# A change to a kernel

A Trainium2 kernel in raw Bass. Each change is traced through the code before it is run; then its result is given, and at the end why.

## The inputs

From the reference program:

~~~python
D_MODEL = 1024
BATCH = 1
SEQ = 512
DEPTH = 1
NSA_HEADS = 8
NSA_KV_GROUPS = 2
NSA_HEAD_DIM = 64
CMP_LEN = 32
CMP_STRIDE = 16
CMP_HIDDEN = 256
SEL_BLOCK = 64
SEL_TOPK = 16
WINDOW = 512
MLA_HEADS = 8
MLA_NOPE = 64
MLA_ROPE = 32
MLA_V = 64
MLA_Q_RANK = 384
MLA_KV_RANK = 256
ROPE_THETA = 10000.0
D_FF = 4 * D_MODEL
Q_BLOCK = 128
EPS = 1e-6
FORCE_BONUS = 1000.0
NSA_HG = NSA_HEADS // NSA_KV_GROUPS
NSA_Q_DIM = NSA_HEADS * NSA_HEAD_DIM
NSA_KV_DIM = NSA_KV_GROUPS * NSA_HEAD_DIM
IN_SPLITS = (NSA_Q_DIM, NSA_KV_DIM, NSA_KV_DIM, NSA_KV_DIM, NSA_KV_DIM, NSA_KV_DIM, NSA_KV_DIM,
             3 * NSA_HEADS, MLA_Q_RANK, MLA_KV_RANK, MLA_ROPE, D_MODEL, D_MODEL)
IN_DIM = sum(IN_SPLITS)
MIX_WIDTH = D_MODEL
M_HEADS = 4
M_HEAD_DIM = (MIX_WIDTH // 2) // M_HEADS
M_WIDTH = M_HEADS * M_HEAD_DIM
CONV_WIDTH = 4
CHUNK = 64
D_HEADS = 4
D_HEAD_DIM = (MIX_WIDTH // 2) // (2 * D_HEADS)
D_WIDTH = D_HEADS * 2 * D_HEAD_DIM
P_HEADS = 8
N_KEYS = 128
P_TOPK = 16
def setup_inputs(seed=0):
    out = dict(first_inputs(seed))
    for name, value in second_inputs(seed + 1).items():
        if name != "x":
            out[name + "_2"] = value
    return out
def setup_inputs(seed=0):
    import zlib
    import numpy as np
    out = dict(_drawn_inputs(seed))
    spreads = {}
    factors = {'b_ada': 3.286,
     'g_mix': 4.855,
     'pe_ck': 8.0,
     'w_ck1': 2.669,
     'pe_cv': 6.224,
     'g_cq': 8.0,
     'g_ckv': 8.0,
     'ada_b_2': 3.416,
     'norm1_g_2': 8.0,
     'conv_b_2': 25.184,
     'mlstm_norm_g_2': 8.0,
     'lambda_q1_2': 3.866,
     'lambda_k1_2': 3.61,
     'lambda_q2_2': 4.738,
     'lambda_k2_2': 4.072,
     'diff_norm_g_2': 8.0,
     'norm2_g_2': 8.0,
     'peer_w_query_2': 3.432,
     'peer_sub_keys_2': 3.425,
     'peer_u_2': 3.867,
     'peer_v_2': 3.453,
     'final_g_2': 8.416}
    for name, (base, spread) in spreads.items():
        noise = np.random.default_rng([zlib.crc32(name.encode()), seed]).standard_normal(out[name].shape)
        drawn = base * np.exp(spread * noise) if base else spread * noise
        out[name] = __import__('jax').numpy.asarray(drawn.astype(out[name].dtype))
    for name, factor in factors.items():
        out[name] = (out[name] * factor).astype(out[name].dtype)
    return out
~~~

## The kernel

This version passes the check below. Parts that the changes do not touch are left out, as marked.

~~~python
from contextlib import ExitStack
import numpy as np
import concourse.bass as bass
from concourse import mybir
ALU = mybir.AluOpType
ACT = mybir.ActivationFunctionType
AXX = mybir.AxisListType.X
F32 = mybir.dt.float32
U32 = mybir.dt.uint32
P = 128
D = 1024
S = 512
T = S // P
# ... lines 14 to 48 left out
for _n in range(NPICK):
    _s = slot_of(_n)
    PREVIOUS[_n] = _seen.get(_s)
    TURN[_n] = 0 if PREVIOUS[_n] is None else TURN[PREVIOUS[_n]] + 1
    _seen[_s] = _n
    PE_BEFORE[_n + 1] = PE_BEFORE[_n] + on_pe(_n)
    DVE_BEFORE[_n + 1] = DVE_BEFORE[_n] + (not on_pe(_n))
# ... lines 56 to 62 stand in the diff
]
BLOCK0, MM0, EV0, MM_THROUGH = {}, {}, {}, []
_b = _m = _e = 0
for _name, _blocks in STREAM:
    BLOCK0[_name], MM0[_name], EV0[_name] = _b, _m, _e
    for _mm, _ev in _blocks:
        _b, _m, _e = _b + 1, _m + _mm, _e + _ev
# ... lines 70 to 79 left out
CONSTS = [("ident", 128), ("mask", 512), ("rope", 512), ("sel", 512), ("iota", 16), ("quad", 4)]
# ... lines 81 to 92 left out
def build(nc, ap, out):
    with ExitStack() as ctx:
        def sb(name, shape, dt=F32):
            return ctx.enter_context(nc.sbuf_tensor(name, shape, dt))
        def sem(name):
            return ctx.enter_context(nc.semaphore(name))
# ... lines 99 to 112 left out
        arena = sb("arena", [P, ARENA])
        def area(kib, *dims, parts=P):
            n = int(np.prod(dims))
            o = int(kib * 256)
            assert o + n <= ARENA, (kib, dims)
            a = arena[0:parts, o:o + n]
            if len(dims) == 2:
                return a.rearrange("p (a b) -> p a b", a=dims[0])
            if len(dims) == 3:
                return a.rearrange("p (a b c) -> p a b c", a=dims[0], b=dims[1])
            return a
        def prow(name, a=0, b=None, rows=slice(0, P)):
            w = dict(PARAMS)[name]
            return prm[rows, PCOL[name] + a:PCOL[name] + (w if b is None else b)]
        def const(name, rows=slice(0, P)):
            return cst[rows, CCOL[name]:CCOL[name] + dict(CONSTS)[name]]
        ident = const("ident")
        mask = const("mask")
        zT = area(0, 14, S)
        vtok = area(28, T, 256)
        qm = area(72, 8, S)
        km = area(0, 8, S)
        vm = area(64, T, S)
        alibi = area(72, 8, S)
# ... lines 137 to 142 stand in the diff
        otmp = area(122, S)
        probN, probM = area(12, 4, S), area(16, 4, S)
        soft = area(108, 6, S)
        probT2 = area(75, 3, S)
        cqT = area(64, 3, S)
        ckvT = zT[:, 11:13, :]
        rt = area(118, 2, S)
# ... lines 150 to 157 left out
        gT = area(32, 16, S)
# ... lines 159 to 199 left out
        def small(a, n, rows=slice(0, P)):
# ... lines 201 to 213 left out
        ssf = small(84, 4)
        prm_loaded, x_loaded, cst_loaded = sem("params_loaded"), sem("x_loaded"), sem("consts_loaded")
        ready = sem("constants_ready")
        w_loaded = [sem("w_loaded0"), sem("w_loaded1")]
        mm_done = sem("mm_done")
        evac = sem("evac")
        tables = sem("tables_loaded")
        ada_loaded = [sem("ada_loaded0"), sem("ada_loaded1")]
        ada_first = [sem(f"ada_first{n}") for n in range(4)]
        ada_summed, ada_taken = sem("ada_summed"), sem("ada_taken")
        stage_done = sem("stage_done")
        act_own = sem("act_own")
        dve_own = sem("dve_own")
        nrm_sq, nrm_mm, nrm_ms, nrm_rt, nrm_inv, nrm_spread, nrm_h, nrm_sh = (
            sem(n) for n in ("nrm_sq", "nrm_mm", "nrm_ms", "nrm_rt", "nrm_inv", "nrm_spread", "nrm_h", "nrm_shifted"))
        stored = sem("stored")
        class Own:
            def __init__(self, eng, s):
                self.eng, self.s, self.n = eng, s, 0
            def __call__(self, ins):
                self.n += 1
                ins.then_inc(self.s, 1)
                self.eng.wait_ge(self.s, self.n)
            def mark(self, ins):
                self.n += 1
                ins.then_inc(self.s, 1)
            def wait(self):
                self.eng.wait_ge(self.s, self.n)
        fences = {}
        def fence(eng, name):
            k = fences[name] = fences.get(name, 0) + 1
            eng.drain().then_inc(stage_done, 1)
            eng.wait_ge(stage_done, 3 * k)
        def tile(i):
            return slice(i * P, (i + 1) * P)
        def bank(b, n=512, rows=slice(0, P)):
            return PS[rows, b, 0:n]
        def block_arrived(pe, n):
            pe.wait_ge(w_loaded[n % 2], 16 * (n // 2 + 1))
        def norm_act(act, name, src, n, dst=None, shift=None, ready=None, second=None):
            b, k = NORM0[name]
            i = 0
            for c in range(n):
                if ready is not None:
                    ready(c)
                for gain in (1.0,) if second is None else (1.0, second(c)):
                    if b + i >= 2:
                        act.wait_ge(nrm_mm, b + i - 1)
                    act.activation(sq[:, i % 2, :], src(c), ACT.Square, scale=gain).then_inc(nrm_sq, 1)
# ... lines 263 to 266 left out
            if shift is not None:
                for c in range(n):
                    act.wait_ge(nrm_h, b + c + 1)
                    act.activation(dst(c), dst(c), ACT.Identity, bias=shift(c)).then_inc(nrm_sh, 1)
# ... lines 271 to 283 left out
        def norm_after(pe, name, j):
# ... lines 285 to 287 left out
            elif j >= 2:
                norm_pe_chunk(pe, name, j - 2, KD)
        def norm_spread_pe(pe, name, b=2, part=0, nth=0):
            pe.wait_ge(nrm_inv, ROOTS_BEFORE[name] + nth + 1)
            for q in range(4):
                ins = pe.matmul(PS[:, b, tile(q)], const("quad")[:, q:q + 1].to_broadcast([P, P]), stat[:, tile(part)],
# ... lines 294 to 297 left out
        def norm_inverse(dve, name, n):
# ... lines 299 to 302 left out
            dve.tensor_scalar(stat[:, 0:P], bank(7, P), 1.0 / (n * P), EPS, ALU.mult, ALU.add).then_inc(nrm_ms, 1)
            dve.wait_ge(nrm_rt, k + 1)
            dve.reciprocal(stat[:, 0:P], stat[:, 0:P]).then_inc(nrm_inv, 1)
        def norm_apply(dve, name, src, n, dst, gain):
            dve.wait_ge(nrm_spread, ROOTS_BEFORE[name] + 1)
            for c in range(n):
                dve.scalar_tensor_tensor(out=dst(c), in0=src(c), scalar=gain(c), in1=bank(2),
                                         op0=ALU.mult, op1=ALU.mult).then_inc(nrm_h, 1)
        def norm_dve(dve, name, src, n, dst, gain):
            norm_inverse(dve, name, n)
            norm_apply(dve, name, src, n, dst, gain)
# ... lines 314 to 321 left out
        def ada_sum(dve, own, n, vec):
# ... lines 323 to 331 left out
            for k in range(1, KD):
                ins = dve.scalar_tensor_tensor(out=total, in0=w[:, k, :], scalar=vec(k), in1=total,
                                               op0=ALU.mult, op1=ALU.add)
# ... lines 335 to 343 left out
        def ada_bias(dve, own, dst, n0, n1, bias):
            dve.wait_ge(ada_taken, n1)
            o, w = ada_column(n0), 4 * (n1 - n0)
            c = slice(o % 48, o % 48 + w)
            own(dve.tensor_tensor(dst[:, c], PS[:, ada_bank(n0), o:o + w], bias[:, c], ALU.add))
        def chunk_pe(pe, name, j, lhs, rhs, dst=None, n=512, pre=None):
            if EV0[name] + j >= 2:
                pe.wait_ge(evac, EV0[name] + j - 1)
            o = bank(j % 2, n) if dst is None else dst
            for a, (l, r) in enumerate(zip(lhs, rhs)):
                if pre is not None:
                    pre(a)
                ins = pe.matmul(o, l, r, start=(a == 0), stop=(a == len(lhs) - 1))
            ins.then_inc(mm_done, 1)
# ... lines 358 to 368 left out
        def layer_pe_loop(pe, name, nblk, kc, act_in, n=512, pre=None):
            per = BLK // kc // P
            with pe.Fori(0, nblk // 2) as i:
                for s in range(2):
                    pe.wait_ge(w_loaded[s], i * 16 + 16 * (BLOCK0[name] // 2 + 1))
                    w = ring[s][:, :].rearrange("p (k m) -> p k m", k=kc)
                    for m in range(per):
                        j = s * per + m
                        pe.wait_ge(evac, i * (2 * per) + EV0[name] + j - 1)
# ... lines 378 to 382 left out
                        ins.then_inc(mm_done, 1)
        class Attention:
            def __init__(self, name, units, kind, probT):
# ... lines 386 to 388 left out
                self.weighed = sem(f"{name}_weighed")
# ... lines 390 to 399 left out
            def pe(self, pe):
                U = self.units
                for u in range(len(U) + 10):
                    if u < len(U):
                        if u >= 2:
                            pe.wait_ge(self.weighed, u - 1)
# ... lines 406 to 409 left out
                    if 0 <= v < len(U):
                        pe.wait_ge(self.weighed if self.kind == "mlstm" else self.exped, v + 1)
# ... lines 412 to 438 left out
            def act(self, act):
                U = self.units
                for u in range(len(U) + 10):
                    if u - 9 in self.last and self.out_act is not None:
                        t = U[u - 9]["tile"]
                        act.wait_ge(self.tok_turned, t + 1)
                        act.activation(self.out_act[:, :, tile(t)], bank(2 + u % 2).rearrange("p (c t) -> p c t", c=4),
                                       ACT.Copy).then_inc(self.tok_out, 1)
                    if u < len(U):
                        if self.kind == "mlstm":
                            if u >= 3:
                                act.wait_ge(self.weighed, u - 2)
                        else:
                            act.wait_ge(self.weighed, u + 1)
# ... lines 453 to 456 left out
                    if 0 <= v < len(U):
# ... lines 458 to 461 left out
                        act.activation(self.probT[0:r, v % 3, 0:n], PS[0:r, 2 + v % 2, 0:n], ACT.Copy).then_inc(self.copied, 1)
# ... lines 463 to 466 left out
            def dve(self, dve, own):
                U = self.units
                for u in range(len(U) + 10):
# ... lines 470 to 481 left out
                    if u < len(U):
# ... lines 483 to 489 left out
                        U[u]["weigh"](dve, own, u % 2, u % 3).then_inc(self.weighed, 1)
# ... lines 491 to 498 left out
        class Pairs:
            def __init__(self, name, pairs, probT, out):
# ... lines 501 to 503 left out
                self.weighed = sem(f"{name}_weighed")
# ... lines 505 to 510 left out
            def pe(self, pe):
                U = self.pairs
                for u in range(len(U) + 5):
                    if u < len(U):
                        if u >= 2:
                            pe.wait_ge(self.weighed, 2 * u - 2)
# ... lines 517 to 541 left out
            def act(self, act):
                U = self.pairs
                for u in range(len(U) + 5):
                    if u < len(U):
                        for i, unit in enumerate(U[u]["units"]):
                            act.wait_ge(self.weighed, 2 * u + i + 1)
                            unit["exp"](act, 2 * (u % 3) + i).then_inc(self.exped, 1)
                    v = u - 2
                    if 0 <= v < len(U):
                        for i, unit in enumerate(U[v]["units"]):
# ... lines 552 to 555 left out
                            act.activation(self.probT[0:r, 2 * (v % 2) + i, 0:n], PS[0:r, 4 + i, 0:n], ACT.Copy).then_inc(self.copied, 1)
# ... lines 557 to 562 left out
            def dve(self, dve, own):
                U = self.pairs
                for u in range(len(U) + 5):
                    self.fill_dve(dve, u)
                    if u < len(U):
# ... lines 568 to 570 left out
                        for i, unit in enumerate(U[u]["units"]):
                            unit["weigh"](dve, own, 2 * (u % 2) + i, 2 * (u % 3) + i).then_inc(self.weighed, 1)
# ... lines 573 to 651 left out
        class Differences:
            def __init__(self, units):
                self.units = units
                self.last = [u for u in range(len(units)) if u + 1 == len(units) or units[u + 1]["tile"] != units[u]["tile"]]
                self.scored, self.weighed, self.exped, self.mixed = (
                    sem(f"dif_{n}") for n in ("scored", "weighed", "exped", "mixed"))
# ... lines 658 to 661 left out
            def pe(self, pe):
                U = self.units
                for u in range(len(U) + 9):
                    if u < len(U):
                        if u >= 2:
                            pe.wait_ge(self.weighed, 2 * u - 2)
# ... lines 668 to 701 left out
            def act(self, act):
                U = self.units
                for u in range(len(U) + 9):
                    if u < len(U):
                        n = U[u]["keys"]
                        for p in range(2):
                            m = 2 * (u % 3) + p
                            act.wait_ge(self.weighed, 2 * u + p + 1)
# ... lines 710 to 712 left out
                    if 0 <= v < len(U):
# ... lines 714 to 717 left out
                        act.activation(probT2[:, v % 2, 0:n], bank(4, n), ACT.Copy).then_inc(self.copied, 1)
# ... lines 719 to 722 left out
            def dve(self, dve, own):
                U = self.units
                for u in range(len(U) + 9):
# ... lines 726 to 731 left out
                    if u - 4 in self.last:
                        t = U[u - 4]["tile"]
                        dve.wait_ge(self.summed, u - 3)
                        dve.tensor_copy(otok, bank(5)).then_inc(self.banks_free, 1)
                        dve.wait_ge(self.banks_free, t + 1)
                        head_ms(dve, own, self)
                    if u < len(U):
# ... lines 739 to 742 left out
                        for p in range(2):
                            m = 2 * (u % 3) + p
                            dve.tensor_tensor_reduce(soft[:, m, 0:n], PS[:, 2 * (u % 2) + p, 0:n], mask[:, (T - 1 - t) * P:S],
                                                     -NSA_SCALE, BIG, ALU.add, ALU.min, nmx6[:, m:m + 1]).then_inc(self.weighed, 1)
# ... lines 747 to 789 left out
        nsa = Pairs("nsa", nsa_pairs(), probN, onT)
# ... lines 791 to 793 left out
        def head_ms(dve, own, att):
            own(dve.tensor_tensor(otmp, otok, otok, ALU.mult))
            own(dve.tensor_reduce(ss4[:, 0:4], heads(otmp, MH), AXX, ALU.add))
            dve.tensor_scalar(ss4[:, 0:4], ss4[:, 0:4], 1.0 / P, EPS, ALU.mult, ALU.add).then_inc(att.ms_ready, 1)
        def mls_finish(dve, own, t):
# ... lines 799 to 803 left out
            ins = dve.tensor_tensor(heads(otok, MH), heads(bank(4), MH), per_head(coef[:, 0:4], MH, P), ALU.mult)
# ... lines 805 to 819 left out
        def gab_pe(pe, u):
# ... lines 821 to 824 left out
            if part == 0:
                if j % 4 == 0:
                    block_arrived(pe, g)
                if j > 0:
                    pe.wait_ge(evac, EV0["gab"] + j)
            w = ring[g % 2][:, :].rearrange("p (k m) -> p k m", k=KD)
            for k in range(4 * part, 4 * part + 4):
                ins = pe.matmul(bank(7), w[:, k, tile(j % 4)], hT[:, k, :], start=(k == 0), stop=(k == KD - 1))
            if part == 1:
                ins.then_inc(mm_done, 1)
        def gab_dve(dve, u):
            j = u // 2 - 1
            if 0 <= j < 16 and u % 2 == 0:
                dve.wait_ge(mm_done, MM0["gab"] + j + 1)
                dve.tensor_copy(gT[:, j, :], bank(7)).then_inc(evac, 1)
        def on_pe_part(pe, u):
# ... lines 841 to 843 left out
            if part == 0:
                if j == 0:
                    block_arrived(pe, BLOCK0["on"])
                else:
                    pe.wait_ge(evac, EV0["on"] + j)
            w = ring[BLOCK0["on"] % 2][:, :].rearrange("p (k m) -> p k m", k=4)
            for k in range(2 * part, 2 * part + 2):
                ins = pe.matmul(bank(7), w[:, k, tile(j)], onT[:, k, :], start=(k == 0), stop=(k == 3))
            if part == 1:
                ins.then_inc(mm_done, 1)
        def on_dve_part(dve, u):
            j = u // 2 - 1
            if 0 <= j < 8 and u % 2 == 0:
                dve.wait_ge(mm_done, MM0["on"] + j + 1)
                if j == 0:
                    dve.wait_ge(gt_sig, 16)
                dve.tensor_tensor(gT[:, j, :], gT[:, j, :], bank(7), ALU.mult).then_inc(evac, 1)
        def in2b_pe(pe, u):
# ... lines 862 to 865 left out
            if part == 0:
                if j % 4 == 0:
                    block_arrived(pe, g)
                if j >= 2:
                    pe.wait_ge(evac, EV0["in2b"] + j - 1)
            w = ring[g % 2][:, :].rearrange("p (k m) -> p k m", k=KD)
            for k in range(4 * part, 4 * part + 4):
                lhs, rhs = (w[:, k, tile(j % 4)], hT[:, k, :]) if j < 8 else (hT[:, k, tile(j - 8)], w[:, k, :])
                ins = pe.matmul(bank(5 + j % 2), lhs, rhs, start=(k == 0), stop=(k == KD - 1))
            if part == 1:
                ins.then_inc(mm_done, 1)
        def in2b_dve(dve, u):
            j = u // 2 - 1
            if 0 <= j < 12 and u % 2 == 0:
                dve.wait_ge(mm_done, MM0["in2b"] + j + 1)
                dve.tensor_copy(dqk[:, j, :] if j < 8 else dv[:, j - 8, :], bank(5 + j % 2)).then_inc(evac, 1)
        def out2_pe(pe, u):
# ... lines 883 to 886 left out
            if part == 0:
                if j % 4 == 0:
                    block_arrived(pe, g)
                if j > 0:
                    pe.wait_ge(evac, EV0["out2"] + j)
            w = ring[g % 2][:, :].rearrange("p (k m) -> p k m", k=KD)
            for k in range(2 * part, 2 * part + 2):
                ins = pe.matmul(bank(6), w[:, k, tile(j % 4)], catT[:, k, :], start=(k == 0), stop=(k == 3))
            if part == 1:
                ins.then_inc(mm_done, 1)
        def out2_dve(dve, u):
            j = u // 2 - 1
            if 0 <= j < 8 and u % 2 == 0:
                dve.wait_ge(mm_done, MM0["out2"] + j + 1)
                take_out2(dve, j, bank(6)).then_inc(evac, 1)
        def take_out2(dve, j, products):
            return dve.scalar_tensor_tensor(out=xT[:, j, :], in0=products, scalar=modc2[:, 16 + j:17 + j],
                                            in1=xT[:, j, :], op0=ALU.mult, op1=ALU.add)
        mla.fill_pe, mla.fill_dve = on_pe_part, on_dve_part
# ... lines 906 to 912 stand in the diff
        y_tmp = sem("y_tmp")
        fc_sq = sem("fc_squared")
        cv_sum = sem("conv_summed")
        gr, gr_x = sem("gate_rows"), sem("gate_rows_abs")
        sk_loaded, sk_done = sem("subkeys_loaded"), sem("subkey_scores")
        dot_ok, gate_ok, wexp_ok, diag_ok = sem("dots"), sem("gates"), sem("expert_weights"), sem("diagonals")
        v_dve, v_pe = sem("values_added_dve"), sem("values_added_pe")
# ... lines 920 to 934 left out
        def _(sp):
            sp.wait_ge(ada_first[3], 16)
            for n in range(NBLK):
                if n >= 2:
                    sp.wait_ge(mm_done, MM_THROUGH[n - 2])
# ... lines 940 to 945 left out
        def _(pe):
# ... lines 947 to 955 left out
            for n in range(4):
# ... lines 957 to 959 left out
                for m in range(4 if n < 3 else 2):
                    chunk_pe(pe, name, 4 * n + m, [w[:, k, tile(m)] for k in range(KD)], [hT[:, k, :] for k in range(KD)],
# ... lines 962 to 964 left out
            for t in range(T):
                chunk_pe(pe, name, 14 + t, [hT[:, k, tile(t)] for k in range(KD)],
# ... lines 967 to 978 left out
            fence(pe, "pe")
            for r in range(2):
# ... lines 981 to 987 left out
                ins.then_inc(mm_done, 1)
            for r in range(2):
                q = slice(64 * r, 64 * r + 62)
# ... lines 991 to 1000 left out
            pe.wait_ge(c_copy, 2)
            for g in range(NG):
                for hc in range(2):
                    ins = pe.matmul(PS[0:NC, 1, 128 + g * DH:128 + (g + 1) * DH],
                                    hidv[:, hc * 62 + g * NC:hc * 62 + (g + 1) * NC],
                                    prow("cv2", hc * DH, (hc + 1) * DH), start=(hc == 0), stop=(hc == 1))
# ... lines 1007 to 1024 stand in the diff
            w = ring[BLOCK0["om"] % 2][:, :].rearrange("p (k m) -> p k m", k=4)
            for m in range(8):
                chunk_pe(pe, "on", 8 + m, [w[:, k, tile(m)] for k in range(4)], [omT[:, k, :] for k in range(4)])
            layer_pe(pe, "out1", 2, KD, lambda k: yT[:, k, :], pre=lambda k: pe.wait_ge(y_tmp, k + 1),
                     after=lambda j: norm_after(pe, "mid", j))
            norm_after(pe, "mid", 8)
# ... lines 1031 to 1033 left out
            fence(pe, "pe")
# ... lines 1035 to 1048 left out
            for n in range(5):
# ... lines 1050 to 1052 left out
                for m in range(1 if n == 2 else 4):
                    j = 4 * n + m - (3 if n > 2 else 0)
                    if n == 3:
                        chunk_pe(pe, name, j, [hT[:, k, tile(m)] for k in range(KD)], [w[:, k, :] for k in range(KD)])
                    else:
                        chunk_pe(pe, name, j, [w[:, k, tile(m)] for k in range(KD)], [hT[:, k, :] for k in range(KD)],
                                 pre=(lambda k: normed(pe, "fin", k)) if j == 0 else None)
                    if j == 14:
                        pe.wait_ge(gr, 1)
                        for h in range(MH):
                            ins = pe.matmul(PS[:, 2 + h, :], const("sel", slice(0, 4))[:, tile(h)], grow[0:4, 4, :],
# ... lines 1064 to 1071 left out
            fence(pe, "pe")
            mls.pe(pe)
            fence(pe, "pe")
            dif.pe(pe)
            fence(pe, "pe")
            for j in range(8):
                w = ring[(BLOCK0["out2"] + j // 4) % 2][:, :].rearrange("p (k m) -> p k m", k=KD)
                chunk_pe(pe, "out2", 8 + j, [w[:, k, tile(j % 4)] for k in range(4, KD)], [catT[:, k, :] for k in range(4, KD)])
# ... lines 1080 to 1087 left out
            def turn(src, t, half, b):
                for c in range(4):
                    ins = pe.transpose(PS[:, b, tile(c)], src[:, 4 * half + c, tile(t)], ident)
                return ins
            for i, (half, c) in enumerate(QUERIES):
# ... lines 1093 to 1096 left out
                chunk_pe(pe, "pq", i, [w[:, k, tile(c % 4)] for k in range(KD)],
# ... lines 1098 to 1102 left out
                if h is not None:
                    pe.wait_ge(evac, EV0["pq"] + QUERIES.index((0, 2 * h + 1)) + 1)
# ... lines 1105 to 1110 left out
            for k in range(KD):
                ins = pe.matmul(PS[:, 6 + k // 4, tile(k % 4)], modc2[:, 40 + k:41 + k].to_broadcast([P, P]), ident,
# ... lines 1113 to 1119 left out
            def values(n0, n1):
                for n in range(n0, n1):
# ... lines 1122 to 1130 left out
                    for b in range(2):
                        ins = pe.matmul(bank(6 + b), diag[:, k % NDIAG, :], rows[slot_of(n)][:, D + b * 512:D + (b + 1) * 512],
# ... lines 1133 to 1135 left out
            pe.wait_ge(evac, EV0["pq"] + len(QUERIES))
# ... lines 1137 to 1155 left out
        def _(act):
# ... lines 1157 to 1166 left out
            for dst, src in ((alibi, ap["alibi"]), (biasc, ap["biasc"])):
                act.dma_start(dst, src).then_inc(tables, 16)
            n = "in1"
            for j in range(18):
                act.wait_ge(mm_done, MM0[n] + j + 1)
                if j < 14:
                    act.activation(zT[:, j, :], bank(j % 2), ACT.Copy).then_inc(evac, 1)
                else:
                    act.activation(vtok[:, j - 14, :], bank(j % 2, 256), ACT.Copy).then_inc(evac, 1)
                if j == 13:
                    norm_act(act, "cq", lambda c: zT[:, 8 + c, :], 3)
                if j == 14:
                    norm_act(act, "ckv", lambda c: zT[:, 11 + c, :], 2)
                if j == 15:
                    act.wait_ge(nrm_mm, NORM0["mid"][0])
                    act.activation(sq[0:24, 0, :], zT[0:24, 13, :], ACT.Sigmoid).then_inc(g_sig, 1)
                if j == 16:
                    act.wait_ge(g_turn, 1)
                    act.activation(gtok, PS[:, 6, 0:96], ACT.Copy)
            fence(act, "act")
            for r in range(2):
                q = slice(64 * r, 64 * r + 62)
                act.wait_ge(mm_done, MM0["ck"] + r + 1)
                act.activation(hsil[q, :], PS[q, 2 + r, 0:256], ACT.Silu).then_inc(c_hid, 1)
# ... lines 1191 to 1200 stand in the diff
            act.activation(small(494, 1), ones[:, 0:1], ACT.Sqrt)
            norm_act(act, "mid", lambda c: xT[:, c, :], KD, lambda c: hT[:, c, :], lambda c: modc[:, 24 + c:25 + c],
                     ready=lambda c: act.wait_ge(evac, EV0["out1"] + c + 1))
            with act.Fori(0, 4) as i:
                for j in range(8):
                    act.wait_ge(evac, i * 8 + (EV0["fc1"] + j + 1))
                    act.activation(aT[:, bass.ds(i * 8 + j, 1), :].rearrange("p a n -> p (a n)"), rbuf[:, j % 2, :],
                                   ACT.Square).then_inc(fc_sq, 1)
            fence(act, "act")
            norm_act(act, "fin", lambda c: xT[:, c, :], KD, lambda c: hT[:, c, :], lambda c: modc2[:, c:c + 1],
                     ready=lambda c: act.wait_ge(evac, EV0["fc2"] + c + 1), second=lambda c: prow("g_final", c, c + 1))
            n = "in2a"
            for j in range(17):
                act.wait_ge(mm_done, MM0[n] + j + 1)
                if j < 8:
                    ins = act.activation(uT[:, j, 3:S + 3], bank(j % 2), ACT.Copy)
                elif j == 8:
                    ins = act.activation(zG, bank(j % 2), ACT.Copy)
                elif j < 13:
                    ins = act.activation(mv[:, j - 9, :], bank(j % 2), ACT.Copy)
                else:
                    ins = act.activation(mo[:, j - 13, :], bank(j % 2), ACT.Sigmoid)
                ins.then_inc(evac, 1)
# ... lines 1224 to 1231 left out
                if j == 12:
                    act.wait_ge(gr, 1)
                    act.activation(grow[0:4, 6, :], grow[0:4, 5, :], ACT.Copy, scale=-1.0).then_inc(gr_act, 1)
# ... lines 1235 to 1237 left out
                if j == 15:
                    act.wait_ge(gr_pe, 1)
                    act.activation(abc, PS[:, 2:6, :], ACT.Copy).then_inc(gr_act, 1)
                    act.wait_ge(gr_pe, 2)
                    act.activation(tok8, PS[:, 6, 0:32], ACT.Copy)
            fence(act, "act")
            mls.act(act)
            fence(act, "act")
            dif.act(act)
            fence(act, "act")
            act.dma_start(skw, ap["subkeys"]).then_inc(sk_loaded, 16)
            norm_act(act, "n2", lambda c: xT[:, c, :], KD, lambda c: hT[:, c, :], lambda c: modc2[:, 24 + c:25 + c],
                     ready=lambda c: act.wait_ge(evac, EV0["out2"] + 8 + c + 1))
            def copy_h2(b):
                act.wait_ge(tt_pe, b + 1)
                act.activation(h2tok[0][:, b * 512:(b + 1) * 512], bank(6 + b), ACT.Copy).then_inc(tt_ev, 1)
            def gate_exps(head):
                t, s16 = head // PH, slice(PK * (head % PH), PK * (head % PH) + PK)
# ... lines 1256 to 1258 left out
            def copy_scores(t):
                act.wait_ge(sk_done, PH + t)
                act.wait_ge(pk_top, t)
                act.activation(sc.rearrange("p (a b c) n -> p b a (c n)", a=2, b=4),
                               PS[:, 2:6, :].rearrange("p b (a n) -> p b a n", a=2), ACT.Copy).then_inc(pk_ev, 1)
            def weights(n0, n1):
                for n in range(n0, n1):
# ... lines 1266 to 1270 left out
                    act.activation(wexp[:, t, e:e + 1], dots[:, e:e + 1], ACT.Copy, scale=gate[:, t, e:e + 1]).then_inc(wexp_ok, 1)
                    if on_pe(n):
# ... lines 1273 to 1276 left out
                        act.activation(diag[:, k % NDIAG, :], ident, ACT.Copy, scale=wexp[:, t, e:e + 1]).then_inc(diag_ok, 1)
# ... lines 1278 to 1284 left out
                    if t < T - 1 and e == 40:
# ... lines 1286 to 1289 left out
                        act.activation(h2tok[(t + 1) % 2].rearrange("p (a n) -> p a n", a=2), PS[:, 0:2, :],
                                       ACT.Copy).then_inc(tt_ev, 1)
            for i, (half, c) in enumerate(QUERIES):
                act.wait_ge(mm_done, MM0["pq"] + i + 1)
                act.activation(pqt[:, c, 256 * half:256 * half + 256], bank(i % 2, 256), ACT.Copy).then_inc(evac, 1)
                h = SCORES_AFTER.get(i)
                if h is not None:
                    act.wait_ge(sk_done, h + 1)
                    act.activation(sc[:, 2 * h:2 * h + 2, :].rearrange("p a n -> p (a n)"),
                                   PS[:, 2 + h % 4, (h // 4) * 256:(h // 4 + 1) * 256], ACT.Copy).then_inc(pk_ev, 1)
# ... lines 1300 to 1309 left out
            act.activation(g2row[:, :, :], PS[:, 6:8, :], ACT.Copy).then_inc(g2_ev, 1)
# ... lines 1311 to 1314 left out
        def _(dve):
# ... lines 1316 to 1321 left out
            own(dve.scalar_tensor_tensor(out=scl[:, 0:8], in0=modc[:, 8:16], scalar=1.0, in1=prow("g_mix"),
                                         op0=ALU.add, op1=ALU.mult))
# ... lines 1324 to 1330 left out
            dve.wait_ge(evac, EV0["in1"] + 8)
            for r in range(2):
                src = zT[:, 6 + r, :]
                for g in range(NG):
                    dve.tensor_copy(stk[r][0:64, g, :], src[g * DH:(g + 1) * DH, :]).then_inc(c_stk, 1)
                    dve.tensor_copy(stk[r][64:128, g, 0:S - 1], src[g * DH:(g + 1) * DH, 1:S]).then_inc(c_stk, 1)
                dve.wait_ge(c_stk, 4 * r + 4)
                for a in range(2):
                    tok = stk[r].rearrange("p g (j s) -> p g j s", s=16)[:, :, a:a + NC, 0:16:2]
                    pos = prow("pek" if r == 0 else "pev", 8 * a, 8 * a + 8)
                    for g in range(NG):
# ... lines 1342 to 1350 stand in the diff
            dve.wait_ge(c_mm, 1)
            own(dve.tensor_copy(kcT, PS[:, 0, 128:128 + NC]))
            dve.wait_ge(c_mm, 2)
            own(dve.tensor_copy(vcm[0:NC, :], PS[0:NC, 1, 128:256]))
            fence(dve, "dve")
# ... lines 1356 to 1379 stand in the diff
            fence(dve, "dve")
            for j in range(8, 16):
                dve.wait_ge(mm_done, MM0["on"] + j + 1)
                if j >= 10:
                    dve.wait_ge(y_tmp, j - 9)
                dve.tensor_tensor(ytmp[:, j % 2, :], gT[:, j, :], bank(j % 2), ALU.mult).then_inc(evac, 1)
                dve.wait_ge(evac, EV0["on"] + j + 1)
                dve.tensor_tensor(yT[:, j - 8, :], gT[:, j - 8, :], ytmp[:, j % 2, :], ALU.add).then_inc(y_tmp, 1)
            def residual(name, mod, gcol, before=None, done=0):
                for j in range(8):
                    if before is not None:
                        before(j)
                    dve.wait_ge(mm_done, MM0[name] + done + j + 1)
                    dve.scalar_tensor_tensor(out=xT[:, j, :], in0=bank(j % 2), scalar=mod[:, gcol + j:gcol + j + 1],
                                             in1=xT[:, j, :], op0=ALU.mult, op1=ALU.add).then_inc(evac, 1)
            residual("out1", modc, 16)
            own(dve.scalar_tensor_tensor(out=scl[:, 0:8], in0=modc[:, 32:40], scalar=1.0, in1=prow("g_mlp"),
                                         op0=ALU.add, op1=ALU.mult))
# ... lines 1398 to 1401 left out
            with dve.Fori(0, 4) as i:
                for j in range(8):
                    dve.wait_ge(mm_done, i * 8 + (MM0["fc1"] + j + 1))
                    dve.wait_ge(fc_sq, i * 8 + (j + 1))
                    dve.tensor_scalar(rbuf[:, j % 2, :], bank(j % 2), 0.0, None, ALU.max).then_inc(evac, 1)
            fence(dve, "dve")
# ... lines 1408 to 1413 left out
            own(dve.scalar_tensor_tensor(out=scl[:, 0:8], in0=modc2[:, 8:16], scalar=1.0, in1=prow("n1g"),
                                         op0=ALU.add, op1=ALU.mult))
# ... lines 1416 to 1419 left out
            own.mark(dve.tensor_scalar(stat[:, P:2 * P], bank(7, P), EPS / D, EPS * EPS, ALU.mult, ALU.add))
            own(dve.tensor_scalar(stat[:, 0:P], bank(7, P), 1.0 / D, EPS, ALU.mult, ALU.add))
            dve.scalar_tensor_tensor(out=stat[:, P:2 * P], in0=PS[:, 7, P:2 * P], scalar=1.0 / D, in1=stat[:, P:2 * P],
                                     op0=ALU.mult, op1=ALU.add).then_inc(nrm_ms, 1)
# ... lines 1424 to 1427 left out
            for c in range(KD):
                dve.scalar_tensor_tensor(out=hT[:, c, :], in0=xT[:, c, :], scalar=scl[:, c:c + 1], in1=bank(2),
# ... lines 1430 to 1432 left out
            for c in range(KD):
                dve.scalar_tensor_tensor(out=xT[:, c, :], in0=xT[:, c, :], scalar=prow("g_final", c, c + 1), in1=bank(3),
# ... lines 1435 to 1437 left out
            for c in range(8):
                dve.wait_ge(evac, EV0["in2a"] + c + 1)
                for j in range(4):
                    wj = prow("convw", 4 * c + j, 4 * c + j + 1)
                    src = uT[:, c, j:j + S]
                    if j == 0:
                        own(dve.tensor_scalar(qk2[:, c, :], src, wj, None, ALU.mult))
                    else:
                        ins = dve.scalar_tensor_tensor(out=qk2[:, c, :], in0=src, scalar=wj, in1=qk2[:, c, :],
                                                       op0=ALU.mult, op1=ALU.add)
# ... lines 1448 to 1450 left out
            dve.wait_ge(evac, EV0["in2a"] + 9)
            f = slice(32, 36)
            own(dve.tensor_scalar(grow[f, 0, :], zG[f, :], prow("gb_f", rows=f), None, ALU.add))
# ... lines 1454 to 1457 left out
            r4 = slice(0, 4)
            own(dve.tensor_tensor(grow[r4, 0, :], grow[f, 2, :], grow[f, 1, :], ALU.subtract))
            own(dve.memset(grow[r4, 1, :], 1.0))
            own(dve.tensor_tensor_scan(grow[r4, 2, :], grow[r4, 1, :], grow[r4, 0, :], 0.0, ALU.mult, ALU.add))
            own(dve.scalar_tensor_tensor(out=grow[r4, 4, :], in0=zG[r4, :], scalar=prow("gb_i", rows=r4), in1=grow[r4, 2, :],
                                         op0=ALU.add, op1=ALU.subtract))
            own(dve.memset(grow[r4, 1, :], 0.0))
            own(dve.tensor_tensor_scan(grow[r4, 5, :], grow[r4, 4, :], grow[r4, 1, :], 0.0, ALU.max, ALU.add))
            dve.tensor_tensor(grow[r4, 3, :], grow[r4, 2, :], grow[r4, 5, :], ALU.add).then_inc(gr, 1)
            for a in range(2):
                own(dve.tensor_tensor_reduce(otmp[:, 0:64], prow("lam", 128 * a, 128 * a + 64), prow("lam", 128 * a + 64, 128 * a + 128),
                                             1.0, 0.0, ALU.mult, ALU.add, lamc[:, a:a + 1]))
# ... lines 1470 to 1472 left out
            own(dve.tensor_scalar(lamc[:, 4:5], lamc[:, 6:7], 0.2, None, ALU.add))
            dve.wait_ge(gr_act, 4)
            for h in range(MH):
                own(dve.tensor_tensor(abcm[:, h, :].rearrange("p (t s) -> p t s", t=T), abc[:, h, :].rearrange("p (t s) -> p t s", t=T),
                                      mask[:, 3 * P:].unsqueeze(1).to_broadcast([P, T, P]), ALU.add))
            fence(dve, "dve")
            mls.dve(dve, own)
            fence(dve, "dve")
            dif.dve(dve, own)
            fence(dve, "dve")
            residual("out2", modc2, 16, done=8)
            own(dve.scalar_tensor_tensor(out=scl[:, 0:8], in0=modc2[:, 32:40], scalar=1.0, in1=prow("n2g"),
                                         op0=ALU.add, op1=ALU.mult))
            norm_dve(dve, "n2", lambda c: xT[:, c, :], KD, lambda c: hT[:, c, :], lambda c: scl[:, c:c + 1])
            def top16(src, val, idx):
                own(dve.max(val[:, 0:8], src))
                own(dve.max_index(idx[:, 0:8], val[:, 0:8], src))
# ... lines 1490 to 1512 left out
            def pick_pairs(t, h):
                own(dve.tensor_tensor(cand.rearrange("p (a b) -> p a b", a=PK),
                                      tkv[:, 2 * h, :].unsqueeze(2).to_broadcast([P, PK, PK]),
                                      tkv[:, 2 * h + 1, :].unsqueeze(1).to_broadcast([P, PK, PK]), ALU.add))
                s16 = slice(PK * h, PK * h + PK)
                top16(cand, fval[:, s16], fpos[:, s16])
                dve.tensor_tensor(gate[:, t, s16], fval[:, s16], fval[:, PK * h:PK * h + 1].to_broadcast([P, PK]), ALU.subtract)\
                   .then_inc(pk_mx, 1)
            def pick_experts(t, h):
                s16 = slice(PK * h, PK * h + PK)
# ... lines 1523 to 1526 left out
                own(dve.tensor_tensor(oneh, fpf.unsqueeze(3).to_broadcast([P, 2, PK, PK]),
                                      const("iota").unsqueeze(1).unsqueeze(1).to_broadcast([P, 2, PK, PK]), ALU.is_equal))
                own(dve.tensor_tensor(oneh, oneh, tkf.unsqueeze(2).to_broadcast([P, 2, PK, PK]), ALU.mult))
                own(dve.tensor_reduce(selv, oneh, AXX, ALU.add))
                own(dve.scalar_tensor_tensor(out=exf, in0=selv[:, 0, :], scalar=float(NKEY), in1=selv[:, 1, :],
                                             op0=ALU.mult, op1=ALU.add))
                dve.tensor_copy(eidx[:, t, s16], exf).then_inc(experts_ok, 1)
                dve.wait_ge(experts_ok, PH * t + h + 1)
            def pick_gates(t, h):
                s16 = slice(PK * h, PK * h + PK)
# ... lines 1537 to 1541 left out
            def dot(n):
# ... lines 1543 to 1547 left out
                dve.tensor_tensor_reduce(u, u, h2tok[t % 2], 1.0, 0.0, ALU.mult, ALU.add, dots[:, e:e + 1]).then_inc(dot_ok, 1)
            def value(n):
# ... lines 1550 to 1556 left out
                else:
                    dve.wait_ge(v_dve, k)
                    dve.scalar_tensor_tensor(out=a, in0=v, scalar=wexp[:, t, e:e + 1], in1=a, op0=ALU.mult, op1=ALU.add)\
                       .then_inc(v_dve, 1)
            def last(t, step):
                a = acc[t % 2]
                h0 = a.rearrange("p (a n) -> p a n", a=2)
                if step == 0:
                    dve.wait_ge(v_dve, DVE_BEFORE[(t + 1) * NSLOT])
                    dve.wait_ge(v_pe, PE_BEFORE[(t + 1) * NSLOT])
                    dve.tensor_tensor(h0, h0, PS[:, 6:8, :], ALU.add).then_inc(v_taken, 1)
# ... lines 1568 to 1570 left out
                if step == 2:
                    dve.wait_ge(x_turned, t + 1)
                    dve.tensor_tensor(h0, h0, PS[:, 0:2, :], ALU.add).then_inc(x_taken, 1)
                if step == 3:
                    dve.wait_ge(x_taken, t + 1)
                    own(dve.tensor_tensor_reduce(fsq, a, a, 1.0, 0.0, ALU.mult, ALU.add, ssf[:, 1:2]))
                    dve.tensor_scalar(ssf[:, 0:1], ssf[:, 1:2], 1.0 / D, EPS, ALU.mult, ALU.add).then_inc(fin_ms, 1)
# ... lines 1578 to 1602 left out
                    value(n)
            for step in range(5):
                last(T - 1, step)
        @block.gpsimd
        def _(pool):
            for n in range(4):
                pool.dma_start(ada_buffer(n), ap["ada"][n]).then_inc(ada_first[n], 16)
            pool.wait_ge(w_loaded[0], 16)
            for n in range(4, 24):
                if n == 12:
                    pool.wait_ge(stage_done, 3 * MIX_FENCE)
                pool.wait_ge(ada_summed, n - 3 if n < 6 else n - 1)
                pool.dma_start(ada_buffer(n), ap["ada"][n]).then_inc(ada_loaded[n % 2], 16)
            for n in range(NPICK):
                t, e, j = n // NSLOT, n % NSLOT, slot_of(n)
                if n % PK == 0:
                    pool.wait_ge(experts_ok, n // PK + 1)
                if n == EARLY + 4:
                    pool.wait_ge(mm_done, MM0["pq"] + len(QUERIES))
                m = PREVIOUS[n]
                if m is not None and on_pe(m):
                    pool.wait_ge(v_pe, PE_BEFORE[m] + 1)
                elif m is not None:
                    pool.wait_ge(v_dve, DVE_BEFORE[m] + 1)
                pool.indirect_dma_start(rows[j], None, ap["peer_uv"],
                                        bass.IndirectOffsetOnAxis(ap=eidx[:, t, e:e + 1], axis=0)).then_inc(landed[j], 16)
def lay_out(inp):
# ... lines 1630 to 1649 left out
    uq = w["w_uq"]
    uqh = []
    for h in range(8):
        m = uq[:, h * 96:(h + 1) * 96]
# ... lines 1654 to 1690 left out
def shape_tables():
# ... lines 1692 to 1702 left out
    rope = np.zeros((P, S))
    rope[64:80], rope[80:96] = np.cos(ang), np.cos(ang)
    rope[96:112], rope[112:128] = -np.sin(ang), np.sin(ang)
# ... lines 1706 to 1710 left out
    tab = dict(quad=quad, ident=np.eye(P), mask=mask, rope=rope, sel=sel, iota=np.broadcast_to(np.arange(PK), (P, PK)))
# ... lines 1712 to 1723 left out
~~~

## The check

Each version is built for the chip and then run in the instruction-level simulator with its race detector on. The run must end, and the outputs must be finite and agree with the reference within bounds. A version can fail by a data race, a semaphore race, a deadlock, NaN or inf, wrong values, a read of memory that it has not written, or a refusal by the build. The simulator fills memory that was never written with NaN and refuses most reads of bytes that still belong to an earlier tile.

## Change 1, to the kernel above

~~~diff
--- before.py
+++ after.py
@@ -56,7 +56,7 @@
 MIX_FENCE = 6
 STREAM = [
     ("in1", [(4, 4)] * 3 + [(6, 6)]), ("ck", [(1, 0)]), ("cv", [(1, 0)]), ("gab", [(4, 4)] * 4),
-    ("uq", [(8, 8)]), ("ukv", [(8, 8)]), ("on", [(8, 8)]), ("om", [(8, 8)]), ("out1", [(4, 4)] * 2),
+    ("uq", [(8, 8)]), ("ukv", [(8, 6)]), ("on", [(8, 8)]), ("om", [(8, 8)]), ("out1", [(4, 4)] * 2),
     ("fc1", [(4, 4)] * 8), ("fc2", [(1, 1)] * 8),
     ("in2a", [(4, 4)] * 2 + [(1, 1)] + [(4, 4)] * 2), ("in2b", [(4, 4)] * 3), ("out2", [(12, 12), (4, 4)]),
     ("pq", [(10, 10), (6, 6), (8, 8), (8, 8)]),
@@ -137,6 +137,7 @@
         biasc = area(88, T, 8, NC)
         onT = area(92, 4, S)
         omT = area(100, 4, S)
+        krot = area(122, S)
         sneg = area(108, 3, S)
         prob = area(114, 3, S)
         otok = area(120, S)
@@ -906,7 +907,7 @@
         dif.fill_pe, dif.fill_dve = out2_pe, out2_dve
         nsa.fill_pe, nsa.fill_dve = gab_pe, gab_dve
         mls.fill_pe, mls.fill_dve = in2b_pe, in2b_dve
-        gt_sig = sem("mix_gates_sigmoid")
+        gt_sig, lifted = sem("mix_gates_sigmoid"), sem("mla_lifted")
         g_sig, g_turn = sem("gates_sigmoid"), sem("gates_turned")
         c_stk, c_win, c_hid, c_turn, c_copy, c_mm = (
             sem(n) for n in ("cmp_stacked", "cmp_windows", "cmp_silu", "cmp_turned", "cmp_copied", "cmp_out"))
@@ -1007,18 +1008,25 @@
             ins.then_inc(c_mm, 1)
             fence(pe, "pe")
             nsa.pe(pe)
-            fence(pe, "pe")
+            pe.drain().then_inc(stage_done, 1)
+            pe.wait_ge(nsa.weighed, 2 * len(nsa.pairs))
             block_arrived(pe, BLOCK0["uq"])
             w = ring[BLOCK0["uq"] % 2][:, 0:3 * D].rearrange("p (k m) -> p k m", k=3)
             for h in range(NH):
+                if h >= 2:
+                    pe.wait_ge(lifted, h - 1)
                 chunk_pe(pe, "uq", h, [w[:, k, tile(h)] for k in range(3)], [cqT[:, k, :] for k in range(3)])
             block_arrived(pe, BLOCK0["ukv"])
             w = ring[BLOCK0["ukv"] % 2][:, 0:2 * D].rearrange("p (k m) -> p k m", k=2)
             for c in range(4):
+                pe.wait_ge(lifted, 7 + c)
                 chunk_pe(pe, "uq", 8 + c, [w[:, k, tile(c)] for k in range(2)], [ckvT[:, k, :] for k in range(2)])
             for t in range(T):
-                chunk_pe(pe, "uq", 12 + t, [ckvT[:, k, tile(t)] for k in range(2)], [w[:, k, 512:1024] for k in range(2)])
-            fence(pe, "pe")
+                chunk_pe(pe, "uq", 12 + t, [ckvT[:, k, tile(t)] for k in range(2)], [w[:, k, 512:1024] for k in range(2)],
+                         dst=bank(4 + t % 2))
+            pe.drain().then_inc(stage_done, 1)
+            pe.wait_ge(lifted, 12)
+            pe.wait_ge(evac, EV0["uq"] + 12)
             mla.pe(pe)
             fence(pe, "pe")
             block_arrived(pe, BLOCK0["om"])
@@ -1191,10 +1199,17 @@
             fence(act, "act")
             nsa.act(act)
             fence(act, "act")
-            with act.Fori(0, 2) as i:
-                for j in range(8):
-                    g = gT[:, bass.ds(i * 8 + j, 1), :].rearrange("p a n -> p (a n)")
-                    act.activation(g, g, ACT.Sigmoid).then_inc(gt_sig, 1)
+            for j in range(16):
+                act.wait_ge(mm_done, MM0["uq"] + j + 1)
+                if j < 8:
+                    act.activation(qm[0:64, j, :], bank(j % 2)[0:64, :], ACT.Copy).then_inc(lifted, 1)
+                    act.activation(km[64:96, j, :], krot[64:96, :], ACT.Copy)
+                    g = gT[:, 2 * j:2 * j + 2, :]
+                    act.activation(g, g, ACT.Sigmoid).then_inc(gt_sig, 2)
+                elif j < 12:
+                    act.activation(km[0:64, 2 * (j - 8), :], bank(j % 2)[0:64, :], ACT.Copy).then_inc(lifted, 1)
+                elif j >= 14:
+                    act.activation(vm[:, j - 12, :], bank(4 + j % 2), ACT.Copy).then_inc(lifted, 1)
             fence(act, "act")
             mla.act(act)
             fence(act, "act")
@@ -1342,9 +1357,15 @@
                         ins = dve.tensor_tensor(win[r][:, 8 * a:8 * a + 8, g, :], tok[:, g, :, :].rearrange("p j b -> p b j"),
                                                 pos.unsqueeze(2).to_broadcast([P, 8, NC]), ALU.add)
                     ins.then_inc(c_win, 1)
+            rope_k, rope_s = slice(64, 96), slice(96, 128)
+            def rotate(src, dst):
+                own(dve.tensor_tensor(rt[rope_k, 0, :], src[rope_k, :], const("rope", rope_k), ALU.mult))
+                own(dve.tensor_tensor(rt[rope_k, 1, :], src[rope_s, :], const("rope", rope_s), ALU.mult))
+                return dve.tensor_tensor(dst, rt[rope_k, 0, :], rt[rope_k, 1, :], ALU.add)
             norm_dve(dve, "cq", lambda c: zT[:, 8 + c, :], 3, lambda c: cqT[:, c, :], lambda c: prow("g_cq", c, c + 1))
             norm_dve(dve, "ckv", lambda c: zT[:, 11 + c, :], 2, lambda c: ckvT[:, c, :], lambda c: prow("g_ckv", c, c + 1))
             fence(dve, "dve")
+            own(rotate(zT[:, 13, :], krot[rope_k, :]))
             for r in range(2):
                 dve.wait_ge(c_turn, r + 1)
                 dve.tensor_copy(hid if r == 0 else hidv, PS[:, 4 + r, 0:124]).then_inc(c_copy, 1)
@@ -1356,24 +1377,14 @@
             dve.wait_ge(tables, 32)
             nsa.dve(dve, own)
             fence(dve, "dve")
-            rope_k, rope_s = slice(64, 96), slice(96, 128)
-            def rotate(src, dst):
-                own(dve.tensor_tensor(rt[rope_k, 0, :], src[rope_k, :], const("rope", rope_k), ALU.mult))
-                own(dve.tensor_tensor(rt[rope_k, 1, :], src[rope_s, :], const("rope", rope_s), ALU.mult))
-                return dve.tensor_tensor(dst, rt[rope_k, 0, :], rt[rope_k, 1, :], ALU.add)
-            own(rotate(zT[:, 13, :], km[rope_k, 0, :]))
-            own(dve.tensor_copy(km[rope_k, 1:8, :], km[rope_k, 0:1, :].to_broadcast([32, 7, S])))
-            for j in range(16):
+            for j in range(14):
                 dve.wait_ge(mm_done, MM0["uq"] + j + 1)
-                b = bank(j % 2)
                 if j < 8:
-                    own(dve.tensor_copy(qm[0:64, j, :], b[0:64, :]))
-                    ins = rotate(b, qm[rope_k, j, :])
+                    ins = rotate(bank(j % 2), qm[rope_k, j, :])
                 elif j < 12:
-                    own(dve.tensor_copy(km[0:64, 2 * (j - 8), :], b[0:64, :]))
-                    ins = dve.tensor_copy(km[0:64, 2 * (j - 8) + 1, :], b[64:128, :])
+                    ins = dve.tensor_copy(km[0:64, 2 * (j - 8) + 1, :], bank(j % 2)[64:128, :])
                 else:
-                    ins = dve.tensor_copy(vm[:, j - 12, :], b)
+                    ins = dve.tensor_copy(vm[:, j - 12, :], bank(4 + j % 2))
                 ins.then_inc(evac, 1)
             fence(dve, "dve")
             mla.dve(dve, own)
~~~

### Trace

Step 1, the hunks in order.
- STREAM: "ukv" goes from (8, 8) to (8, 6), so every later EV0 drops by 2.
- `krot = area(122, S)`: arena KiB 122 to 124, the same place as `otmp`.
- New semaphore `lifted`.
- PE: the fence after `nsa.pe` becomes a bare drain with `stage_done` +1 and a wait on `nsa.weighed`. `lifted` waits are added. Chunks 12 to 15 move to banks 4 and 5. The fence before `mla.pe` becomes a bare drain with +1 and waits on `lifted` and `evac`.
- ACT: the Fori of sigmoids becomes 16 trips that evacuate part of qm, km and vm and do the sigmoids.
- DVE: `rotate` is defined earlier and the key rotation goes to `krot` before nsa. The evacuation loop shrinks to 14 trips.

Step 2, evac count. DVE trips j=0..13 give 14 increments; STREAM declares 8+6=14. `chunk_pe` waits `EV0+j-1`: j=2 waits for 1, j=8 for 7, j=15 for 14, which DVE's trip 13 supplies. mm_done stays 16 and PE issues 8+4+4=16. The counts agree.

Step 3, lifted count. ACT gives 8 (j=0..7), 4 (j=8..11) and 2 (j=14, 15), 14 in all. For h=2 PE waits for 1, the release of bank 0 by ACT; h=7 waits for 6. c=0 (j=8, bank 0) waits for 7, which covers j=6; c=3 (j=11) waits for 10, which covers j=9. Each reuse of banks 0 and 1 has both readers covered, DVE's by evac.

Step 4, do ACT and DVE collide in one bank? For j<8 ACT reads `bank(j % 2)[0:64, :]` and `rotate` reads partitions 64:96 and 96:128. For j=8..11 ACT reads 0:64 and DVE 64:128. The Trainium skill's PSUM page counts a collision per bank and 32-partition quadrant, and these quadrants differ. For j=12, 13 only DVE reads banks 4 and 5; for j=14, 15 only ACT. PE's j=14 needs evac 13, so DVE's read of bank 4 for j=12 is over. No collision here.

Step 5, may PE write banks 0 and 1 before nsa has ended elsewhere? It waits for all `nsa.weighed`, the increments of the weigh instructions that release the score banks; the score matmuls and other users of those banks are in left-out lines. Banks 4 and 5 are read by ACT in nsa (`PS[0:r, 4 + i, 0:n]`). PE reaches j=12 only after lifted 10, which ACT gives after its own fence 3, so nsa's reads are over.

Step 6, krot. Written by DVE with `own(rotate(zT[:, 13, :], krot[rope_k, :]))` ahead of nsa, read by ACT after its nsa fence, so the write is ordered. Rows 64:96 only are written and only those read. The printed writes of `otmp` are in head_ms and the lamc lines, all later; whether left-out nsa code uses KiB 122 is not visible. rt covers KiB 118 to 122 and is finished by DVE before its own nsa weighing.

Step 7, qm, km and vm. qm (72 to 88) replaces alibi after ACT's fence 3. vm (64 to 72) overlaps cqT (64 to 70), but it is written from j=12, when uq's matmuls have finished by mm_done. km (0 to 16) and probN (12 to 20) meet only after the fence. mla's first scores need lifted 12 and evac 12, which covers all qm and km writes, the ACT copies of krot included, since they precede later ACT increments. vm's last parts are before fence 4 of ACT and DVE; the mixing waits on `copied`, which ACT gives after its fence 4. `gt_sig` totals 8×2=16, as `on_dve_part` asks.

Step 8, the fence arithmetic. `fence` does `k = fences[name] = fences.get(name, 0) + 1` and then `eng.wait_ge(stage_done, 3 * k)`. The two bare drains increment `stage_done` but leave `fences["pe"]` alone. Before the change PE's calls number: 1 after in1's stage, 2 after c_mm, 3 after nsa, 4 after ukv, 5 after mla. Now the call after `mla.pe(pe)` is PE's third, with threshold 9 where ACT and DVE wait for 15.

Is 9 already met there? PE itself gave 4 increments and then its fifth; ACT and DVE passed fence 3 and, for mla to run, fence 4, so at least 13 have arrived. The PE wait holds nothing back.

Step 9, what did that fence order? After it PE issues `chunk_pe(pe, "on", 8 + m, ..., [omT[:, k, :] for k in range(4)])`, reading all token tiles of omT. mla's output leaves through ACT, in the copy that gives `tok_out` +1. The constructor call of mla is left out, but omT has to be its output. For the last tile PE does the mixing matmuls, which release ACT, and ACT copies their sums while PE goes on.

Step 10, does another wait close it? `block_arrived` concerns the weight DMA. `chunk_pe` for j=8 waits evac EV0["on"]+7, increments of `on_dve_part` on DVE, which say nothing of ACT's last copy. PE's own drain covers PE alone. Left-out lines of Pairs.pe could wait on `tok_out` when they reuse the output's bank, which would cover earlier tiles; nothing printed covers the final one. So PE reads omT's tile 3 while ACT may still write it: read after write across engines without order.

Step 11, the later fences. They stay short by 6: after the "mid" norm PE waits 12 in place of 18, and the fence between `mls.pe` and `dif.pe` is equally short. Thus PE may start dif's matmuls while ACT or DVE still handles mls's last tile and its banks. This is the same fault again.

Do the short waits make a hang or a meeting of wrong increments? PE still gives one increment per stage, so 3k is reached for ACT and DVE. PE's fourth increment needs lifted values from after ACT's fence 3, and its sixth needs y_tmp from after DVE's fence 5, so ACT and DVE are not released early there. No deadlock follows.

Step 12, DVE's `rt`. The next trip's first multiply rewrites `rt[.,0]` after the preceding add without a wait; it is a write after a read on one in-order engine. The skill's stated hazard is a read after a write, so this is weaker than step 9.

Step 13, weighing. The handover of qm, km, vm and the banks is sound, but PE's fence number is two behind from mla on. The race detector needs only the missing order, and the first place is the om projection reading omT against ACT's last copy. Wrong values could follow but come behind it. The forecast is a data race.

Verdict before the run: it fails with a data race (chance of passing: 5 in 100).

### Result

The version failed with a data race.

~~~text
RaceCondition: Single-core race (core 0)
WRITE(arena) without proper synchronization with prior op READ(arena) which is DVE instruction #490, but this WRITE is only synchronized with DVE instructions through #489.
Prior Instruction I-9492 : DVE TensorTensor wait:S[dve_own]>=215 out=[dt.float32@arena_set+2072832:[[32100, 32], [1, 512]]] in=[dt.float32@arena_set+2084608:[[32100, 32], [1, 512]], dt.float32@arena_set+2085120:[[32100, 32], [1, 512]]] op=AluOpType.add  update:S[evac]++1
Current Instruction I-9494 : DVE TensorTensor wait:S[mm_done]>=38 out=[dt.float32@arena_set+2084608:[[32100, 32], [1, 512]]] in=[dt.float32@PS_set+262656:[[4096, 32], [1, 512]], dt.float32@cst_set+108416:[[1684, 32], [1, 512]]] op=AluOpType.mult  update:S[dve_own]++1
~~~

## Trying a fix

Step 12 found this: I-9492 is trip 0's add reading `rt`, I-9494 trip 1's first multiply (`mm_done` 36+2=38) rewriting it at 2084608. Step 12 excused it; the removed `own(tensor_copy)` had ordered it. `evac` must. The patch also mends steps 8 to 11's fence numbering.

~~~diff
--- before.py
+++ after.py
@@ -1011,4 +1011,5 @@
             pe.drain().then_inc(stage_done, 1)
             pe.wait_ge(nsa.weighed, 2 * len(nsa.pairs))
+            fences["pe"] += 1
             block_arrived(pe, BLOCK0["uq"])
             w = ring[BLOCK0["uq"] % 2][:, 0:3 * D].rearrange("p (k m) -> p k m", k=3)
@@ -1027,4 +1028,5 @@
             pe.drain().then_inc(stage_done, 1)
             pe.wait_ge(lifted, 12)
+            fences["pe"] += 1
             pe.wait_ge(evac, EV0["uq"] + 12)
             mla.pe(pe)
@@ -1381,4 +1383,5 @@
                 dve.wait_ge(mm_done, MM0["uq"] + j + 1)
                 if j < 8:
+                    dve.wait_ge(evac, EV0["uq"] + j)
                     ins = rotate(bank(j % 2), qm[rope_k, j, :])
                 elif j < 12:
~~~

Before trip j, DVE has given `EV0["uq"] + j` increments of `evac`, the last by the preceding add, so the wait covers both reads of `rt` and can always be met. Counting the two bare drains makes PE's fence after `mla.pe` wait for 15, like ACT's and DVE's. No increment is added, so no deadlock is expected. The remaining risk is a left-out user of KiB 122 or of a bank. Chance of passing: 85 in 100.

The patched version passed the check.

The run confirms the order on `rt`: the patched version, not run on a chip, passed. The patch cures that fault and keeps the change's split of the evacuation. The forecast's "the last by the preceding add" is false for j=0, where `gab_dve` gave the last `evac` increment and the wait orders nothing new. Its "DVE has given" is false too: ACT gave the 18 increments of "in1". The wait still covers the preceding add, because it asks for every increment given so far. Its "No increment is added, so no deadlock is expected" does not follow, since an added wait alone can hang; that the run ended shows that these waits are met. PE again waits for ACT and DVE after `mla.pe`. No run tested the two `fences["pe"] += 1` lines alone, so they are not proven.

## Why change 1 failed

The deciding rule is the message's: between two DVE compute instructions, too, a write needs a wait or an explicit drain that covers the earlier reader, and here DVE had waited only for what came before it. The old `own` wait stood on a later DVE copy and so covered the add as well. Whether a chip would be harmed is not shown: neither version was run on one, and the stale results that the Trainium skill's VectorE page reports are reads after writes, while this pair is a write after a read.

The trace in hindsight. The forecast was right, but by a wrong cause: steps 8 to 10 decided it on PE's fence count.

Step 12 is false in "this is weaker than step 9": this pair is the one reported. Step 13 is false in "the first place is the om projection reading omT": the first report comes in trips 0 to 1 of the DVE loop, before `mla.pe`.

The recounted thresholds, 9 for 15 and 12 for 18, hold. No run shows that second fault; the patched version removes it by counting PE's two bare drains in `fences["pe"]`.

Steps 5, 6 and 10 rested on left-out lines, and step 9 inferred mla's output buffer. The result settles step 12's doubt for the checker only.

To carry over. When a change takes an instruction wrapped in `own` out of an engine's stream, check which earlier, unwaited instruction that wait also covered, above all a reader of scratch that the next trip rewrites.
